# Two-layer trunk with LRU, retention and attention mixers and a feed-forward

A Trainium2 kernel in Tile, and a series of changes to it. Each change is traced through the code, then its result is given.

The kernel keeps eight 128 x 640 activation chunks `x` in SBUF and runs two layers over them, each a gated feed-forward, a normalised mixer stage (convolution with a gated recurrence, retention, two attentions) and a second gated feed-forward. Large products are done on TensorE as three matmuls of high and low F32R halves (`mm3`), with weights fetched into "wide" slots by `take` and split by ScalarE and VectorE. Inside `mixers`, each part is a Python generator, and the string `ORDER` fixes the order in which their steps are written into the program. Tile orders engines by the data they share; tiles of one tag share a fixed number of slots, taken at first write in code order. PSUM has two tags, `S` (two banks each) and `M` (one bank each), whose counts are reset by `banks(2, 4)` at the `|` in `ORDER`.

## The inputs

The reference program's inputs, by name, type and shape:

~~~text
x_prompt: float32 [1, 128, 1024]
x_sample: float32 [1, 512, 1024]
cache_a_k: float32 [1, 2, 256, 2, 64]
cache_a_v: float32 [1, 2, 256, 2, 64]
cache_b_k: float32 [1, 2, 256, 2, 64]
cache_b_v: float32 [1, 2, 256, 2, 64]
state_c: float32 [1, 2, 2, 256]
state_d: float32 [1, 2, 2, 4, 64, 64]
c: float32 [1, 1024]
c_ctx: float32 [1024]
norm1_g: float32 [2, 1024]
norm2_g: float32 [2, 1024]
norm3_g: float32 [2, 1024]
w_mod: float32 [2, 1024, 9216]
b_mod: float32 [2, 9216]
ffn1_wg: float32 [2, 1024, 2816]
ffn1_wu: float32 [2, 1024, 2816]
ffn1_wd: float32 [2, 2816, 1024]
ffn2_wg: float32 [2, 1024, 2816]
ffn2_wu: float32 [2, 1024, 2816]
ffn2_wd: float32 [2, 2816, 1024]
w_in: float32 [2, 1024, 2560]
w_out: float32 [2, 1024, 1024]
a_qn: float32 [2, 64]
a_kn: float32 [2, 64]
a_sink: float32 [2, 4]
b_qn: float32 [2, 64]
b_kn: float32 [2, 64]
c_conv_w: float32 [2, 4, 256]
c_conv_b: float32 [2, 256]
c_wa: float32 [2, 2, 4, 64, 64]
c_ba: float32 [2, 2, 256]
c_wx: float32 [2, 2, 4, 64, 64]
c_bx: float32 [2, 2, 256]
c_lambda: float32 [2, 2, 256]
d_theta: float32 [2, 2, 4]
d_norm_g: float32 [2, 256]
~~~

## The kernel

This version passes the check below. Parts that the changes do not touch are left out, as marked.

~~~python
import concourse.bass as bass
import concourse.tile as tile
from concourse import mybir
F32 = mybir.dt.float32
F32R = mybir.dt.float32r
BF = mybir.dt.bfloat16
AF = mybir.ActivationFunctionType
OP = mybir.AluOpType
AX = mybir.AxisListType.X
L = 2
T = 640
CTX = 128
KC = 8
FF = 22
PARTS = ((0, 4), (4, 8), (8, 12), (12, 16), (16, 19), (19, 22))
PLAIN = ((5, 4), (4, 3))
ONPOOL = (1, 1)
SUMS = (2, 1)
CONSTS = 4
NMOD = ((48, 40), (40, 0))
AHEAD = 2
DEEP = 7
TICKS = (3.0, 0.3, 0.8, 1.0)
HALF = ((320, 640), (0, 320))
EPS = 1e-6
SLOT = 648
NSLOT = 41
NTHIN = 14
NALT = 5
NWIDE = 15
NLAST = (6, 3)
LEAD = 1
APART = (0, 6, 7)
SUM_AT = 50
BC_AT = 80
SUM1 = 1
BC1 = 4
ORDER = (
    "CaCCCCvLvrLarvvvLLLbsLvpLrprbrssrqsrsrLsptrsLpppqLp|!sputpLsptcqpcmccpMmqMmmcqtMmMmmqmMMmmqMqMcmcqMm"
    "MuqmmqqccMMMmmmucMmMnnnuNcNNnnNnMNnnMNNmMncNncnnNNcnnNnNmnNNNMnNnNNnMccnMNNN",) * L
def segs(a, b):
    out = []
    if a < CTX:
        out.append((a, min(b, CTX), 1))
    if b > CTX:
        out.append((max(a, CTX), b, 0))
    return out
def trunk(tc, A, O):
    nc = tc.nc
    V, S, G, PE, D = nc.vector, nc.scalar, nc.gpsimd, nc.tensor, nc.sync
    from contextlib import ExitStack, nullcontext
    with ExitStack() as es:
        cp = es.enter_context(tc.tile_pool(name="const", bufs=1))
        lp = es.enter_context(tc.tile_pool(name="layer", bufs=1))
        wp = es.enter_context(tc.tile_pool(name="work", bufs=NSLOT))
        pp = es.enter_context(tc.tile_pool(name="wide", bufs=NWIDE))
        sm = es.enter_context(tc.tile_pool(name="small", bufs=4))
        psum = {}
        def banks(two, one):
            if psum:
                psum["cm"].__exit__(None, None, None)
            psum["cm"] = tc.tile_pool(name="psum", bufs=1, space=bass.MemoryType.PSUM, reuse_waits="tile")
            psum.update(pool=psum["cm"].__enter__(), two=two, one=one)
        banks(3, 2)
        alt = {}
        def other():
            if alt:
                alt["cm"].__exit__(None, None, None)
            alt["cm"] = tc.tile_pool(name="alt", bufs=1, reuse_waits="tile")
            alt.update(pool=alt["cm"].__enter__(), n=0)
        def slot(name, dt=F32, w=SLOT):
            return wp.tile([128, w], dt, tag="w", name=name)
        def thin(name, w):
            return alt["pool"].tile([128, w], F32, tag="t", name=name, bufs=NTHIN)
        def tslot(name):
            alt["n"] += 1
            if alt["n"] > NALT:
                return slot(name, F32R, T)
            return alt["pool"].tile([128, T], F32R, tag="T", name=name, bufs=NALT)
        def wide(name, w=1024, dt=F32):
            return pp.tile([128, w], dt, tag="wide", name=name)
        def small(name, w, p=128):
            return sm.tile([p, w], F32, tag=name, name=name)
        def psS(name):
            return psum["pool"].tile([128, 1024], F32, tag="S", name=name, bufs=psum["two"])
        def psM(name):
            return psum["pool"].tile([128, 512], F32, tag="M", name=name, bufs=psum["one"])
        def load(name, w, src=None, dt=F32, pool=None, p=128):
            t = (pool or cp).tile([p, w], dt, name=name, tag=name)
            D.dma_start(out=t, in_=A[name] if src is None else src)
            return t
        def bcast(name, w, off=0, pool=None, tag=None):
            t = (pool or cp).tile([128, w], F32, name=tag or name, tag=tag or name)
            src = A[name]
            D.dma_start(out=t, in_=bass.AP(tensor=src.tensor, offset=src.offset + off, ap=[[0, 128], [1, w]]))
            return t
# ... lines 97 to 100 left out
        x = [cp.tile([128, T], F32, name=f"x{d}") for d in range(KC)]
# ... lines 102 to 107 left out
        ng32 = cp.tile([128, L * 24], F32, name="ng32")
        nb1 = cp.tile([128, KC], F32, name="nb1")
        ones = cp.tile([128, 1], F32, name="ones")
        V.memset(ones, 1.0)
        neghalf = cp.tile([128, 16], F32, name="neghalf")
# ... lines 113 to 119 left out
        def fetch(upto):
            while state["raw"] <= min(upto, len(raws) - 1):
                i = state["raw"]
                ap, n = raws[i]
                raw = wide("raw")
                dst = raw[:, :n]
                if len(ap.shape) == 3:
                    dst = dst.rearrange("p (a b) -> p a b", a=ap.shape[1])
                elif len(ap.shape) == 4:
                    dst = dst.rearrange("p (a b c) -> p a b c", a=ap.shape[1], b=ap.shape[2])
                D.dma_start(out=dst, in_=ap)
                tiles[i] = raw
                state["raw"] += 1
        def parts(src, n):
            if n <= 512:
                t = wide("wp", dt=F32R)
                hi, lo = t[:, :n], t[:, 512:512 + n]
            else:
                hi, lo = wide("whi", dt=F32R)[:, :n], wide("wlo", dt=F32R)[:, :n]
            def go():
                S.activation(hi, src, AF.Copy)
                V.tensor_sub(lo, src, hi.bitcast(F32))
            if state["hold"] is None:
                go()
            else:
                state["hold"].append(go)
            return hi, lo
        def take(ahead=2, deep=0):
            i = state["taken"]
            state["taken"] += 1
            while state["ready"] <= min(i + ahead, len(items) - 1):
                r, make = items[state["ready"]]
                fetch(r)
                fetched[state["ready"]] = make()
                state["ready"] += 1
            fetch(items[min(i + ahead + deep, len(items) - 1)][0])
            return fetched.pop(i)
        def plain(ap, n):
            raws.append((ap, n))
            r = len(raws) - 1
            items.append((r, lambda: parts(tiles.pop(r)[:, :n], n)))
        def halved(ap, n):
            raws.append((ap, 2 * n))
            r = len(raws) - 1
            items.append((r, lambda: parts(tiles[r][:, :n], n)))
            items.append((r, lambda: parts(tiles.pop(r)[:, n:2 * n], n)))
# ... lines 166 to 170 left out
            def a11():
                st["g"] = tiles.pop(r - 1)
                return parts(st["g"][:, :512], 512)
            def s1():
                st["u"] = u = tiles.pop(r)
                st["s"] = wide("ws")
                V.tensor_add(st["s"][:, :512], u[:, :512], u[:, 512:])
                return parts(st["s"][:, :512], 512)
            def s2():
                V.tensor_sub(st["s"][:, 512:], st["s"][:, :512], st["g"][:, :512])
                return parts(st["s"][:, 512:], 512)
            def s4():
                st["s4"] = wide("ws")
                V.tensor_sub(st["s4"][:, :512], st["g"][:, 512:], st["s"][:, 512:])
                return parts(st["s4"][:, :512], 512)
            def s3():
                V.tensor_sub(st["s4"][:, 512:], st["g"][:, :512], st["u"][:, :512])
                return parts(st["s4"][:, 512:], 512)
# ... lines 189 to 223 left out
        plan()
        def mm3(out, wh, wl, xh, xl, first, last, more=False):
            PE.matmul(out, wh, xh, start=first, stop=False, skip_group_check=more)
            PE.matmul(out, wh, xl, start=False, stop=False, skip_group_check=more)
            mark["pe"] = PE.matmul(out, wl, xh, start=False, stop=last, skip_group_check=more)
        def split(src, name, w=T):
            h = slot(name + "h", F32R, w)
            l = slot(name + "l", F32R, w)
            S.activation(h, src, AF.Copy)
            V.tensor_sub(l, src, h.bitcast(F32))
            return h, l
# ... lines 235 to 237 left out
        def mod_step(n=1):
            while n > 0 and modpos["i"] < len(modq):
                modq[modpos["i"]]()
                modpos["i"] += 1
                n -= 1
        def mod_until(key):
            while key not in modt:
                mod_step()
        cond = {}
        def load_cond():
            for c in range(2):
                t = wide("cond", 1024)
                src = A["cond"]
                D.dma_start(out=t, in_=bass.AP(tensor=src.tensor, offset=src.offset + c * 1024, ap=[[0, 128], [1, 1024]]))
                S.activation(t, t, AF.Silu)
                cond[c] = t
        def mod_row(l, g, k, c):
            if (l, g) not in modraw:
                modraw[(l, g)] = sm.tile([128, 2, KC], F32, tag="modraw", name="modraw", bufs=3)
            if c == 0:
                modraw["w"] = wide("wm")
                D.dma_start(out=modraw["w"], in_=A["wmod"][l, g * 8 + k])
            junk = slot("junk", BF, 1024)
            V.scalar_tensor_tensor(junk, modraw["w"], 1.0, cond[c], OP.mult, OP.mult,
                                   accum_out=modraw[(l, g)][:, c, k:k + 1])
        def mod_tick(l, g, k, c):
            def go():
                mod_row(l, g, k, c)
                if k == KC - 1 and c == 1:
                    mod_post(l, g, 0, KC)
            return go
        early = {}
        def after_start(n=""):
            st = ExitStack()
            for m in ("dma", "act" + n, "dve" + n):
                st.enter_context(tc.issue_after(mark[m].ins))
            return st
        def mod_load(k):
            early[k] = []
            for g in range(2):
                for i in range(2):
                    w = slot("wm", F32, 512)
                    mark["dma"] = D.dma_start(out=w, in_=A["wm0"][g * 8 + k, :, 512 * i:512 * i + 512])
                    early[k].append(w)
# ... lines 282 to 297 left out
        def mod_post(l, g, k0, k1, raw=None):
            if k0 == 0:
                modfin[(l, g)] = cp.tile([128, 2, KC], F32, name=f"mod{g}", tag=f"mod{g}", bufs=1)
# ... lines 301 to 328 left out
        def sumsq(d, a, b, apart):
            sq = nst.setdefault("sq", {})
            if d in apart and d not in sq:
                sq[d] = slot("sq", F32, T)
            if d in apart:
                S.activation(sq[d][:, a:b], x[d][:, a:b], AF.Square)
            else:
                t = slot("sqt", F32, T)
                S.activation(t[:, a:b], x[d][:, a:b], AF.Square)
                mark["sum"] = V.tensor_add(sq[0][:, a:b], sq[0][:, a:b], t[:, a:b])
# ... lines 339 to 352 left out
        def norm_bcast(half, p=None):
            r = nst[half]
            p = psM("nbc") if p is None else p
            for j in range(4):
                PE.transpose(p[:, 80 * j:80 * j + 80], r[:80, j:j + 1].to_broadcast([80, 128]), idn[:80, :80])
            nst[("b", half)] = p
        def norm_t(half, k, sc, t=None):
            a, b = HALF[half]
            p = nst[("b", half)]
            t = slot("nt", F32, T) if t is None else t
            for s0, s1, c in segs(a, b):
                V.scalar_tensor_tensor(t[:, s0:s1], x[k][:, s0:s1], sc[:, c, k:k + 1], p[:, s0 - a:s1 - a],
                                       OP.mult, OP.mult)
            return t
        def norm_h(half, k, h, t, sh, keep=False):
            a, b = HALF[half]
            if k not in h:
# ... lines 370 to 402 left out
        def quarters(h, q):
            for j, t4 in enumerate(q["t4"]):
                th, tl = h[j]
                S.activation(th[:, 320:], t4[:, 320:], AF.Copy)
                V.tensor_sub(tl[:, 320:], t4[:, 320:], th[:, 320:].bitcast(F32))
            one, two = slice(0, 320), slice(320, 640)
            cut = lambda t, c: (t[0][:, c], t[1][:, c])
            return {"11": [cut(h[j], one) for j in range(4)], "21": [cut(h[j + 4], one) for j in range(4)],
                    "22": [cut(h[j + 4], two) for j in range(4)], "t1": [cut(q["t12"][j], one) for j in range(4)],
                    "t2": [cut(q["t12"][j], two) for j in range(4)], "t4": [cut(h[j], two) for j in range(4)],
                    "t3": [cut(q["t3"][j // 2], (one, two)[j % 2]) for j in range(4)]}
        def gemm(out, unit, xs, a, b, off=0, nk=KC, ks=None, base=0):
            wh, wl = unit
            for k in range(nk) if ks is None else ks:
                w0 = off + k * 128
                xh, xl = xs[k]
                mm3(out[:, a - base:b - base], wh[:, w0:w0 + 128], wl[:, w0:w0 + 128], xh[:, a:b], xl[:, a:b], k == 0, k == nk - 1)
# ... lines 420 to 480 left out
        def ffn(l, w, nxt, nmod):
# ... lines 482 to 486 left out
            def tick(kind):
                acc[0] += TICKS[kind]
                if not cond or nmod == 0:
                    return
                if acc[1] is None:
                    acc[1] = acc[0] - TICKS[kind]
                    acc.append(modpos["i"])
                want = acc[2] + int(2 * nmod * min(1.0, (acc[0] - acc[1]) / (total - acc[1]) + 1e-9))
                mod_step(want - modpos["i"])
# ... lines 496 to 499 left out
            def strassen(q):
                X = psS("x")[:, :320]
                Y = psM("y")[:, :320]
                Z = psM("z")[:, :320]
# ... lines 504 to 533 left out
            for pi, (k0, k1) in enumerate(PARTS):
# ... lines 535 to 576 left out
                for _ in down(KC, 1, k1 - k0, hid, range(k0, k1), gate, end and nxt, n=NLAST[0]):
                    if not end:
                        tick(2)
        def down(nd, per, nk, xs, ks, gate, final=False, halves=False, n=0):
            def evac(d, pv, a, b, base=0):
                for s0, s1, c in segs(a, b):
                    V.scalar_tensor_tensor(x[d][:, s0:s1], pv[:, s0 - base:s1 - base], gate[:, c, d:d + 1], x[d][:, s0:s1],
                                           OP.mult, OP.add)
                if final:
                    sumsq(d, a, b, APART)
# ... lines 587 to 626 left out
        C = {}
        def mixer_consts():
            rcos = load("rcos", 256)
            rsin = load("rsin", 256)
            masks = load("masks", 256, dt=BF)
            idb = cp.tile([128, 128], BF, name="idb")
            V.tensor_copy(idb, idn)
            blk2 = load("blk2", 2)
            ccol = load("ccol", L * 40)
            scol = load("scol", 2)
            sink = bcast("sink", L * 4)
            negsink = cp.tile([128, L * 4], F32, name="negsink")
            V.tensor_scalar(negsink, sink, -1.0, None, OP.mult)
            stc = cp.tile([128, L, 2, 2], F32, name="stc")
            temps = wide("temps")
            used = [0]
            def tiny(name, w):
                if name in ("lru_n", "lru_p", "lg", "nlg", "kdec", "dgain8"):
                    return cp.tile([128, w], F32, name=name)
                used[0] += w
                return temps[:, used[0] - w:used[0]]
            def atanh2(z, w, nm):
                z2 = tiny(nm + "z2", w)
                V.tensor_mul(z2, z, z)
                r = tiny(nm + "r", w)
                V.memset(r, 2.0 / 17.0)
                for k in range(7, -1, -1):
                    V.tensor_mul(r, r, z2)
                    V.tensor_scalar(r, r, 2.0 / (2 * k + 1), None, OP.add)
                V.tensor_mul(r, r, z)
                return r
            yield
            ebase = tiny("ebase", 24)
            V.memset(ebase, 2.718281828459045)
            lam = ccol[:, 28 * L:32 * L]
            w = 4 * L
            nlam = tiny("nlam", w)
            V.tensor_scalar(nlam, lam, -1.0, None, OP.mult)
            sp_e = tiny("sp_e", w)
            V.tensor_tensor(sp_e, nlam, lam, op=OP.min)
            G.tensor_tensor(sp_e, ebase[:, :w], sp_e, op=OP.pow)
            yield
            sp_z = tiny("sp_z", w)
            V.tensor_scalar(sp_z, sp_e, 2.0, None, OP.add)
            V.reciprocal(sp_z, sp_z)
# ... lines 672 to 674 left out
            V.tensor_add(sp, sp, nlam)
            lru_n = tiny("lru_n", w)
            V.tensor_scalar(lru_n, sp, -8.0, None, OP.mult)
            lru_p = tiny("lru_p", w)
            V.tensor_scalar(lru_p, sp, 8.0, None, OP.mult)
            yield
            wl_ = 12 * L
            th = load("theta", wl_)
            lg_e = tiny("lg_e", wl_)
            G.tensor_tensor(lg_e, ebase[:, :wl_], th, op=OP.pow)
            yield
            lg_m = tiny("lg_m", wl_)
            V.tensor_scalar(lg_m, lg_e, 0.5, None, OP.is_le)
            lg_z = tiny("lg_z", wl_)
            V.tensor_scalar(lg_z, lg_e, 0.5, None, OP.min)
            lg_d = tiny("lg_d", wl_)
            V.tensor_scalar(lg_d, lg_z, -1.0, 2.0, OP.mult, OP.add)
            V.reciprocal(lg_d, lg_d)
            V.tensor_mul(lg_z, lg_z, lg_d)
            yield
            lg_s = atanh2(lg_z, wl_, "lg")
            yield
            lg_l = tiny("lg_l", wl_)
            V.tensor_scalar(lg_l, lg_e, -1.0, 1.0, OP.mult, OP.add)
            V.tensor_scalar(lg_e, lg_m, -0.5, 1.0, OP.mult, OP.add)
            lg_q = tiny("lg_q", wl_)
            V.tensor_tensor(lg_q, lg_l, lg_e, op=OP.min)
            S.activation(lg_l, lg_q, AF.Ln)
            yield
            V.tensor_mul(lg_s, lg_s, lg_m)
            V.tensor_scalar(lg_m, lg_m, -1.0, 1.0, OP.mult, OP.add)
            V.tensor_mul(lg_l, lg_l, lg_m)
            lg = tiny("lg", wl_)
            V.tensor_sub(lg, lg_l, lg_s)
            nlg = tiny("nlg", wl_)
            V.tensor_scalar(nlg, lg, -1.0, None, OP.mult)
            yield
            kd_x = tiny("kd_x", 8 * L)
            for l in range(L):
                V.tensor_scalar(kd_x[:, 8 * l:8 * l + 4], lg[:, 12 * l:12 * l + 4], scol[:, 1:2], None, OP.mult)
                V.tensor_scalar(kd_x[:, 8 * l + 4:8 * l + 8], lg[:, 12 * l + 4:12 * l + 8], scol[:, 0:1], None, OP.mult)
            kdec = tiny("kdec", 8 * L)
            G.tensor_tensor(kdec, ebase[:, :8 * L], kd_x, op=OP.pow)
            dgain = ccol[:, 38 * L:40 * L]
            dgain8 = tiny("dgain8", 2 * L)
            V.tensor_scalar(dgain8, dgain, 8.0, None, OP.mult)
            C.update(rcos=rcos, rsin=rsin, masks=masks, idb=idb, blk2=blk2, ccol=ccol, sink=sink, negsink=negsink, stc=stc, lru_n=lru_n, lru_p=lru_p, lg=lg, nlg=nlg, kdec=kdec, dgain8=dgain8)
        def mixers(l):
            rcos, rsin, masks, idb, blk2, ccol, sink, negsink, stc, lru_n, lru_p, lg, nlg, kdec, dgain8 = [C[n] for n in "rcos rsin masks idb blk2 ccol sink negsink stc lru_n lru_p lg nlg kdec dgain8".split()]
            cc = ccol
            CW = lambda j, c: cc[:, l * 10 + c * 5 + j:l * 10 + c * 5 + j + 1]
            o1 = 10 * L
            BA = lambda d, c: cc[:, o1 + l * 4 + d * 2 + c:o1 + l * 4 + d * 2 + c + 1]
            o2 = 14 * L
            BX = lambda d, c: cc[:, o2 + l * 4 + d * 2 + c:o2 + l * 4 + d * 2 + c + 1]
            o3 = 18 * L
            H0 = lambda d, c: cc[:, o3 + l * 4 + d * 2 + c:o3 + l * 4 + d * 2 + c + 1]
            o4 = 22 * L
            DG = lambda c: dgain8[:, l * 2 + c:l * 2 + c + 1]
            SN = lambda d, c: lru_n[:, l * 4 + d * 2 + c:l * 4 + d * 2 + c + 1]
            SPc = lambda d, c: lru_p[:, l * 4 + d * 2 + c:l * 4 + d * 2 + c + 1]
            wg = wide("wg", 1024).rearrange("p (a b) -> p a b", a=8)
            D.dma_start(out=wg, in_=A["wgate"][l])
            s0 = lp.tile([128, 2, 2, 64], F32, name="s0")
            D.dma_start(out=s0, in_=A["s0"][l])
            mixed = {}
            other()
            h, (v0, v1, vcx), _ = first(l, 1)
            sg = []
            for v in (v0, v1):
                t = slot("sg", F32, T)
                S.activation(t, v, AF.Silu)
                sg.append(t)
            def tchunk(name):
                u = take()
                v = psS(name)[:, 192:832]
                for a, b in HALF:
                    gemm(v, u, h, a, b)
                return v
            ys = []
            def conv(v, c):
# ... lines 756 to 758 left out
                G.memset(xp[:, 645:646], 0.0)
                S.activation(xp[:, 2:130], v[:, 0:128], AF.Copy)
                S.activation(xp[:, 133:645], v[:, 128:640], AF.Copy)
                y = slot("y")
                V.tensor_scalar(y[:, :643], xp[:, 2:645], CW(2, c), CW(4, c), OP.mult, OP.add)
# ... lines 764 to 768 left out
            def gates(c):
                y = ys[c]
                out = []
                for d in range(2):
                    for ax in range(2):
                        p = psS("gate")[:, 190:833]
                        wgt = wg[:, (d * 2 + ax) * 2 + c, :]
                        PE.matmul(p[:, 0:322], wgt, y[:, 0:322], start=True, stop=True)
                        PE.matmul(p[:, 322:643], wgt, y[:, 322:643], start=True, stop=True)
                        t = slot("ri")
                        act["sig"] = S.activation(t[:, :643], p, AF.Sigmoid, bias=BA(d, c) if ax == 0 else BX(d, c))
                        out.append(t)
                return out
            def gelu_in(v):
                x2 = slot("x2", F32, T)
                cy = slot("cy", F32, T)
                S.activation(x2, v, AF.Square)
                S.activation(cy, v, AF.Copy)
                V.tensor_scalar(x2, x2, 0.044715, 1.0, OP.mult, OP.add)
                G.tensor_mul(x2, x2, cy)
                return x2, cy
            cys, gts = [], []
            def branch():
                conv(tchunk("cx"), 1)
                yield
                for c in range(2):
                    cys.append(gelu_in(tchunk("cy")))
                    yield
                    gts.append(gates(c))
                    yield
            def behind(name):
                return tc.issue_after(act[name].ins) if name in act else nullcontext()
            def lru():
                hs = {}
# ... lines 803 to 873 left out
            def dvalues():
                us = [take(2), take(1)]
                for c in range(2):
                    dvn[c] = slot("dvn", F32, T)
                yield
                for b in range(5):
                    p = nat_block(us, b, 4, 256)
                    for c in range(2):
                        S.activation(dvn[c][:, b * 128:b * 128 + 128], p[:, c * 128:c * 128 + 128], AF.Copy)
                    yield
# ... lines 884 to 894 left out
            def retention(c):
# ... lines 896 to 912 left out
                for d in range(2):
                    for hh in range(2):
                        r0 = hh * 64
                        PE.matmul(o[r0:r0 + 64, :], s0[r0:r0 + 64, d, c, :], qd[c][d][r0:r0 + 64, :],
                                  start=d == 0, stop=False)
                kh, kl = kT[c]
                qh, ql = qT[c]
                def scores(j):
                    p = psS("rs")
                    for hh in range(2):
                        r0 = slice(hh * 64, hh * 64 + 64)
                        ks = slice(128 + j * 128, 256 + j * 128)
                        mm3(p[:, hh * 512:hh * 512 + 512], kh[r0, ks], kl[r0, ks], qh[r0, 128:640], ql[r0, 128:640],
                            True, True)
                    pm = []
                    for hh in range(2):
                        t = slot("pm", F32, 512)
                        V.tensor_mul(t, p[:, hh * 512:hh * 512 + 512], tts[hh][:, 384 - 128 * j:896 - 128 * j])
                        pm.append(t)
                    return pm
                def pv(j, pm):
                    for hh in range(2):
                        PE.matmul(o[hh * 64:hh * 64 + 64, :], dv(j + 1)[:, hh * 64:hh * 64 + 64],
                                  pm[hh], start=False, stop=j == 3)
                pm = scores(0)
                yield
# ... lines 939 to 944 left out
                for hh in range(2):
                    r0 = slice(hh * 64, hh * 64 + 64)
                    mm3(p[:, hh * 512:hh * 512 + 128], kh[r0, 0:128], kl[r0, 0:128], qh[r0, 0:128], ql[r0, 0:128],
                        True, True)
                pmc = thin("pmc", 256)
                for hh in range(2):
                    V.tensor_mul(pmc[:, hh * 128:hh * 128 + 128], p[:, hh * 512:hh * 512 + 128], tts[hh][:, 384:512])
                pv(3, pm)
                ob = slot("ro", F32, T)
                S.activation(ob[:, 128:640], o, AF.Copy)
                yield
                oc = psM("roc")
                for hh in range(2):
                    PE.matmul(oc[hh * 64:hh * 64 + 64, :128], dv(0)[:, hh * 64:hh * 64 + 64],
                              pmc[:, hh * 128:hh * 128 + 128], start=True, stop=True)
                S.activation(ob[:, 0:128], oc[:, :128], AF.Copy)
                sq = slot("rsq", F32, T)
                S.activation(sq, ob, AF.Square)
                pk = psM("kt")
                PE.transpose(pk[:, :128], kc[c], idn)
                kd = thin("kd", 256)
                for d in range(2):
                    for hh in range(2):
                        V.tensor_scalar(kd[:, (d * 2 + hh) * 64:(d * 2 + hh) * 64 + 64], pk[:, hh * 64:hh * 64 + 64],
                                        kdec[:, 8 * l + d * 4 + 2 * c + hh:8 * l + d * 4 + 2 * c + hh + 1], None, OP.mult)
                yield
                pst = psM("st")
                for d in range(2):
                    for hh in range(2):
                        i = d * 2 + hh
                        PE.matmul(pst[:64, i * 64:i * 64 + 64], kd[:, i * 64:i * 64 + 64],
                                  dv(0)[:, hh * 64:hh * 64 + 64], start=True, stop=True)
                so = thin("so", 256)
                S.activation(so[:64], pst[:64, :256], AF.Copy)
                D.dma_start(out=O["std"][l, c], in_=so[:64])
                pn = psM("rn")
                for b in range(5):
                    PE.matmul(pn[:, 2 * b:2 * b + 2], sq[:, b * 128:b * 128 + 128], blk2, start=True, stop=True)
                ss = small("rss", 10)
                V.tensor_scalar(ss, pn[:, :10], 64.0 * EPS, None, OP.add)
                rr = small("rrr", 10)
                G.tensor_tensor(rr, ss, neghalf[:, :10], op=OP.pow)
                yield
                pb = psS("rb")
                for b in range(5):
                    for hh in range(2):
                        PE.matmul(pb[hh * 64:hh * 64 + 64, b * 128:b * 128 + 128],
                                  rr[:, 2 * b + hh:2 * b + hh + 1].to_broadcast([128, 64]), idn, start=True, stop=True)
                V.scalar_tensor_tensor(ob, ob, DG(c), pb[:, :640], OP.mult, OP.mult)
                G.tensor_mul(ob, ob, sg[c])
                mixed[6 + c] = split(ob, "mx")
                yield
            att = {}
            def qkv(m):
                gain = slot("gain", F32, 384)
                gsrc = A["gain"]
                D.dma_start(out=gain, in_=bass.AP(tensor=gsrc.tensor, offset=gsrc.offset + l * 768 + m * 384,
                                                  ap=[[0, 128], [1, 384]]))
                V.tensor_scalar(gain, gain, 8.0, None, OP.mult)
                vn = slot("vn", F32, T)
                qk = [slot("qkh", F32R, T) for _ in range(3)], [slot("qkl", F32R, T) for _ in range(3)]
                att[m] = (qk, vn)
                ready = trs.setdefault(m, [])
                def tr(tiles, blocks, chunks):
                    for i_, c in enumerate(chunks):
                        p = psM("tr")
                        t0, n = blocks[0] * 128, len(blocks) * 128
                        for i, b in enumerate(blocks):
                            PE.transpose(p[:, i * 128:i * 128 + 128], tiles[b][:, i_ * 128:i_ * 128 + 128], idn)
                        S.activation(qk[0][c][:, t0:t0 + n], p[:, :n], AF.Copy)
                        V.tensor_sub(qk[1][c][:, t0:t0 + n], p[:, :n], qk[0][c][:, t0:t0 + n].bitcast(F32))
                for pas in range(2):
                    nh, chunks, g0 = ((2, (2,), 256), (4, (0, 1), 0))[pas]
                    nw = nh * 64
                    us = [take(2), take(1)]
                    yield
                    tiles = {}
                    for b in range(5):
                        p = nat_block(us, b, 4, 256)
                        sq = thin("qsq", 256)
                        q = thin("q", 256)
                        S.activation(q[:, :nw], p[:, :nw], AF.Copy)
                        S.activation(sq[:, :nw], p[:, :nw], AF.Square)
                        if pas == 0:
                            S.activation(vn[:, b * 128:b * 128 + 128], p[:, 128:256], AF.Copy)
                        ss = small("qss", 4)
                        V.tensor_reduce(ss[:, :nh], sq[:, :nw].rearrange("p (h d) -> p h d", h=nh), AX, OP.add)
                        V.tensor_scalar(ss[:, :nh], ss[:, :nh], 64.0 * EPS, None, OP.add)
                        rr = small("qrr", 4)
                        G.tensor_tensor(rr[:, :nh], ss[:, :nh], neghalf[:, :nh], op=OP.pow)
                        q3 = q[:, :nw].rearrange("p (h d) -> p h d", h=nh)
                        V.tensor_mul(q3, q3,
                                     rr[:, :nh].unsqueeze(2).to_broadcast([128, nh, 64]))
                        G.tensor_mul(q[:, :nw], q[:, :nw], gain[:, g0:g0 + nw])
                        if b == 0:
                            if pas == 0:
                                D.dma_start(out=O["kv"][l, 2 * m], in_=q[:, 0:128])
                                D.dma_start(out=O["kv"][l, 2 * m + 1], in_=vn[:, 0:128])
                        else:
                            n = b - 1
                            r = thin("r", 256)
                            r4 = r[:, :nw].rearrange("p (h a d) -> p h a d", h=nh, a=4)
                            q4 = q[:, :nw].rearrange("p (h a d) -> p h a d", h=nh, a=4)
                            sn = rsin[:, n * 64:n * 64 + 64].rearrange("p (a d) -> p a d", a=4)
                            for a in range(2):
                                V.tensor_mul(r4[:, :, a::2, :], q4[:, :, 1 - a::2, :],
                                             sn[:, None, a::2, :].to_broadcast([128, nh, 2, 16]))
                            cs = rcos[:, None, n * 64:n * 64 + 64].to_broadcast([128, nh, 64])
                            G.tensor_mul(q3, q3, cs)
                            V.tensor_add(q[:, :nw], q[:, :nw], r[:, :nw])
                        tiles[b] = q
                        if b == 0:
                            ready.append(lambda t=tiles, c=chunks: tr(t, (0,), c))
                        if b == 4:
                            ready.append(lambda t=tiles, c=chunks: tr(t, (1, 2, 3, 4), c))
                        yield
            trs = {}
            def qktr(m):
                for i in range(4):
                    trs[m][i]()
                    yield
            cache = {}
            def load_cache():
                ck = slot("ck", F32, 512)
                D.dma_start(out=ck, in_=A["ck"][l])
                cv = slot("cv", F32, 512)
                D.dma_start(out=cv, in_=A["cv"][l])
                cache["k"], cache["v"] = split(ck, "ck", 512), cv
            def attention(m):
                (qkh, qkl), vn = att[m]
                (ckh, ckl), cv = cache["k"], cache["v"]
                for g in range(2):
                    if (2 * m + g) not in mixed:
                        mixed[2 * m + g] = (slot("mxh", F32R, T), slot("mxl", F32R, T))
                items = []
                for b in range(5):
                    for g in range(2):
                        for kv in range(2):
                            items.append((b, g, kv))
                def scores(b, g, kv):
                    r = slice(kv * 64, kv * 64 + 64)
                    qh, ql = qkh[g][r, b * 128:b * 128 + 128], qkl[g][r, b * 128:b * 128 + 128]
                    p = psS("sc")
                    if b == 0:
                        mm3(p[:, 512:640], qh, ql, qkh[2][r, 0:128], qkl[2][r, 0:128], True, True)
                        lo, hi = 512, 640
                        vs = [vn[:, 0:128]]
                    else:
                        n = b - 1
                        mm3(p[:, 256:512], qh, ql, ckh[r, m * 256:m * 256 + 256], ckl[r, m * 256:m * 256 + 256], True, True)
                        n0, n1 = (max(0, n - 1), min(4, n + 2)) if m == 0 else (0, 4)
                        w = (n1 - n0) * 128
                        k0 = 128 + n0 * 128
                        band = [(n - 1, 0), (n + 1, 1)] if m == 0 else []
                        band = [(j, i) for j, i in band if n0 <= j < n1]
                        mm3(p[:, 512:512 + w], qh, ql, qkh[2][r, k0:k0 + w], qkl[2][r, k0:k0 + w], True, not band)
                        for e, (j, i) in enumerate(band):
                            c0 = 512 + (j - n0) * 128
                            PE.matmul(p[:, c0:c0 + 128], idb, masks[:, i * 128:i * 128 + 128], start=False,
                                      stop=e == len(band) - 1)
                        lo, hi = 256, 512 + w
                        vs = [cv[:, m * 256 + i * 128:m * 256 + i * 128 + 128] for i in range(2)]
                        vs += [vn[:, 128 + j * 128:256 + j * 128] for j in range(n0, n1)]
                    w = hi - lo
                    mx = small("mx", 1)
                    V.tensor_reduce(mx, p[:, lo:hi], AX, OP.max)
                    nm = small("nm", 1)
                    if m == 0:
                        si = l * 4 + g * 2 + kv
                        V.tensor_scalar(nm, mx, -0.125, negsink[:, si:si + 1], OP.mult, OP.min)
                    else:
                        V.tensor_scalar(nm, mx, -0.125, None, OP.mult)
                    P = wide("P", 768)
                    sums = small("sum", 1)
                    S.activation(P[:, :w], p[:, lo:hi], AF.Exp, bias=nm, scale=0.125, accum_out=sums)
                    if m == 0:
                        es_ = small("esink", 1)
                        S.activation(es_, sink[:, si:si + 1], AF.Exp, bias=nm)
                        V.tensor_add(sums, sums, es_)
                    rc = small("rc", 1)
                    V.reciprocal(rc, sums)
                    V.tensor_scalar(P[:, :w], P[:, :w], rc, None, OP.mult)
                    return P, w, vs
                def trans(P, w):
                    t = wide("PT", 768)
                    h = (w // 128 + 1) // 2 * 128
                    for a0, a1 in ((0, h), (h, w)):
                        if a1 > a0:
                            p = psM("pt")
                            for c0 in range(a0, a1, 128):
                                PE.transpose(p[:, c0 - a0:c0 - a0 + 128], P[:, c0:c0 + 128], idn)
                            S.activation(t[:, a0:a1], p[:, :a1 - a0], AF.Copy)
                    return t
                def pv(b, g, pts, vs):
                    o = psM("ao")
                    nb = len(vs)
                    for i in range(nb):
                        for kv in range(2):
                            PE.matmul(o[kv * 64:kv * 64 + 64, :128], vs[i][:, kv * 64:kv * 64 + 64],
                                      pts[kv][:, i * 128:i * 128 + 128], start=i == 0, stop=i == nb - 1)
                    mh, ml = mixed[2 * m + g]
                    t0 = b * 128
                    S.activation(mh[:, t0:t0 + 128], o[:, :128], AF.Copy)
                    V.tensor_sub(ml[:, t0:t0 + 128], o[:, :128], mh[:, t0:t0 + 128].bitcast(F32))
                q = []
                def ahead():
                    for it in items:
                        q.append(scores(*it))
                        yield
                def behind():
                    pts = {}
                    ready = None
                    for b, g, kv in items:
                        P, w, vs = q.pop(0)
                        pts[kv] = trans(P, w)
                        if ready:
                            pv(*ready)
                            ready = None
                        if kv == 1:
                            ready = (b, g, (pts[0], pts[1]), vs)
                            pts = {}
# ... lines 1166 to 1170 left out
            def att_step(m, i):
                if m not in attm:
                    attm[m] = attention(m)
                yield from attm[m][i]
            mod_until((l, 5))
            g2 = modt[(l, 5)]
            streams = {"C": branch(), "L": lru(), "a": dproj(0), "b": dproj(1), "v": dvalues(),
                       "r": retention(0), "s": retention(1), "p": qkv(0), "q": qkv(1), "t": qktr(0), "u": qktr(1),
                       "m": att_step(0, 0), "M": att_step(0, 1), "n": att_step(1, 0), "N": att_step(1, 1),
                       "c": down(KC, 2, 4, mixed, (4, 5, 6, 7), g2, halves=True)}
            for t in ORDER[l]:
                if t == "!":
                    load_cache()
                elif t == "|":
                    banks(2, 4)
                else:
                    next(streams[t])
            for g in streams.values():
# ... lines 1189 to 1220 left out
def _layout(inp):
# ... lines 1222 to 1234 left out
    def cols(w):
        l, k, n = w.shape
        return w.reshape(l, 8, 128, n // 128, 128).transpose(0, 3, 2, 1, 4).reshape(l, n // 128, 128, 1024)
# ... lines 1238 to 1244 left out
    def dn(w):
        return w.reshape(L, 22, 128, 8, 128).transpose(0, 3, 2, 1, 4).reshape(L, 8, 128, 22 * 128)
# ... lines 1247 to 1253 left out
    def nat(cols_, kper):
        m = w[:, :, cols_]
        n = m.shape[-1]
        return m.reshape(L, 8 // kper, kper, 128, n).transpose(0, 1, 3, 2, 4).reshape(L, 8 // kper, 128, kper * n)
# ... lines 1258 to 1270 left out
    col = np.tile(np.arange(64), 8).astype(f)
# ... lines 1272 to 1290 left out
    def pc(v):
        return v.reshape(-1, 128).T
# ... lines 1293 to 1312 left out
    a["gain"] = asc(np.stack([np.concatenate([np.tile(g[p + "_qn"], (1, 4)), np.tile(g[p + "_kn"], (1, 2))], 1)
# ... lines 1314 to 1319 left out
_OUTS = {"y": (8, 128, 640), "kv": (L, 4, 128, 128), "stc": (128, L, 2, 2), "std": (L, 2, 64, 256)}
def kernel(**inputs):
# ... lines 1322 to 1326 left out
    A = {k[3:]: nc.dram_tensor(k, v.shape, mybir.dt.from_np(v.dtype), kind="ExternalInput").ap()
         for k, v in arrays.items()}
    O = {k: nc.dram_tensor("out_" + k, s, F32, kind="ExternalOutput").ap() for k, s in _OUTS.items()}
# ... lines 1330 to 1341 left out
~~~

## The check

Each version is built for the chip and then run in the instruction-level simulator with its race detector on. The run must end, and the outputs must be finite and agree with the reference within bounds. A version can fail by a data race (a PSUM bank conflict among them), a semaphore race, a deadlock, NaN or inf, wrong values, a read of memory that it has not written, or a refusal by the build. The simulator fills memory that was never written with NaN and refuses most reads of bytes that still belong to an earlier tile. Tile gives a tile its slot at its first write; tiles of one tag take their slots in the order in which the code first writes them, while other ready work may be reordered; a deadlock over slots is found when the kernel is built.

## Change 1, to the kernel above

~~~diff
--- before.py
+++ after.py
@@ -22,6 +22,7 @@
 DEEP = 7
 TICKS = (3.0, 0.3, 0.8, 1.0)
 HALF = ((320, 640), (0, 320))
+ROWS = (slice(0, 64), slice(64, 128))
 EPS = 1e-6
 SLOT = 648
 NSLOT = 41
@@ -36,8 +37,8 @@
 SUM1 = 1
 BC1 = 4
 ORDER = (
-    "CaCCCCvLvrLarvvvLLLbsLvpLrprbrssrqsrsrLsptrsLpppqLp|!sputpLsptcqpcmccpMmqMmmcqtMmMmmqmMMmmqMqMcmcqMm"
-    "MuqmmqqccMMMmmmucMmMnnnuNcNNnnNnMNnnMNNmMncNncnnNNcnnNnNmnNNNMnNnNNnMccnMNNN",) * L
+    "CaCCCCvLvrLarvvvLLLbsLvpLrprbrssrqsrsrLsptrsLpppqLp|spqtpqLsptqpqpqtq!mqmqmqMmqMmuMmcMmMmuMmMmcMmuMm"
+    "cMmMmuMmMmcMmMmcMmMmcMnMncMMnNncNnNncNnNncNnNncNnNncNnNncNnNncNnNncNnNncNNNN",) * L
 def segs(a, b):
     out = []
     if a < CTX:
@@ -1002,17 +1003,29 @@
                                                   ap=[[0, 128], [1, 384]]))
                 V.tensor_scalar(gain, gain, 8.0, None, OP.mult)
                 vn = slot("vn", F32, T)
-                qk = [slot("qkh", F32R, T) for _ in range(3)], [slot("qkl", F32R, T) for _ in range(3)]
-                att[m] = (qk, vn)
+                qs, ks = [], []
+                att[m] = (qs, ks, vn)
                 ready = trs.setdefault(m, [])
                 def tr(tiles, blocks, chunks):
-                    for i_, c in enumerate(chunks):
+                    t0, n = blocks[0] * 128, len(blocks) * 128
+                    c = slice(t0, t0 + n)
+                    if len(chunks) == 1 and not ks:
+                        ks.extend((slot("kkh", F32R, T), slot("kkl", F32R, T)) for _ in ROWS)
+                    if len(chunks) == 2 and not qs:
+                        qs.extend([slot("q2", F32R, T) for _ in ROWS] for _ in range(2))
+                    for i_ in range(2):
                         p = psM("tr")
-                        t0, n = blocks[0] * 128, len(blocks) * 128
                         for i, b in enumerate(blocks):
                             PE.transpose(p[:, i * 128:i * 128 + 128], tiles[b][:, i_ * 128:i_ * 128 + 128], idn)
-                        S.activation(qk[0][c][:, t0:t0 + n], p[:, :n], AF.Copy)
-                        V.tensor_sub(qk[1][c][:, t0:t0 + n], p[:, :n], qk[0][c][:, t0:t0 + n].bitcast(F32))
+                        if len(chunks) == 1:
+                            hi, lo = ks[i_]
+                            S.activation(hi[:, c], p[:, :n], AF.Copy)
+                            V.tensor_sub(lo[:, c], p[:, :n], hi[:, c].bitcast(F32))
+                        else:
+                            for kv in range(2):
+                                t, r, o = qs[i_][kv], ROWS[kv], ROWS[1 - kv]
+                                S.activation(t[r, c], p[r, :n], AF.Copy)
+                                V.tensor_sub(t[o, c], p[r, :n], t[r, c].bitcast(F32))
                 for pas in range(2):
                     nh, chunks, g0 = ((2, (2,), 256), (4, (0, 1), 0))[pas]
                     nw = nh * 64
@@ -1065,14 +1078,18 @@
                     yield
             cache = {}
             def load_cache():
-                ck = slot("ck", F32, 512)
-                D.dma_start(out=ck, in_=A["ck"][l])
+                cache["k"] = []
+                for kv in range(2):
+                    ck = wide("ck", 512)
+                    for r in ROWS:
+                        D.dma_start(out=ck[r], in_=A["ck"][l][ROWS[kv]])
+                    cache["k"].append(parts(ck, 512))
                 cv = slot("cv", F32, 512)
                 D.dma_start(out=cv, in_=A["cv"][l])
-                cache["k"], cache["v"] = split(ck, "ck", 512), cv
+                cache["v"] = cv
             def attention(m):
-                (qkh, qkl), vn = att[m]
-                (ckh, ckl), cv = cache["k"], cache["v"]
+                qs, ks, vn = att[m]
+                cv = cache["v"]
                 for g in range(2):
                     if (2 * m + g) not in mixed:
                         mixed[2 * m + g] = (slot("mxh", F32R, T), slot("mxl", F32R, T))
@@ -1082,22 +1099,24 @@
                         for kv in range(2):
                             items.append((b, g, kv))
                 def scores(b, g, kv):
-                    r = slice(kv * 64, kv * 64 + 64)
-                    qh, ql = qkh[g][r, b * 128:b * 128 + 128], qkl[g][r, b * 128:b * 128 + 128]
+                    q2 = qs[g][kv][:, b * 128:b * 128 + 128]
+                    def mm2(out, keys, c, last=True):
+                        PE.matmul(out, q2, keys[0][:, c], start=True, stop=False)
+                        PE.matmul(out, q2, keys[1][:, c], start=False, stop=last)
                     p = psS("sc")
                     if b == 0:
-                        mm3(p[:, 512:640], qh, ql, qkh[2][r, 0:128], qkl[2][r, 0:128], True, True)
+                        mm2(p[:, 512:640], ks[kv], slice(0, 128))
                         lo, hi = 512, 640
                         vs = [vn[:, 0:128]]
                     else:
                         n = b - 1
-                        mm3(p[:, 256:512], qh, ql, ckh[r, m * 256:m * 256 + 256], ckl[r, m * 256:m * 256 + 256], True, True)
+                        mm2(p[:, 256:512], cache["k"][kv], slice(m * 256, m * 256 + 256))
                         n0, n1 = (max(0, n - 1), min(4, n + 2)) if m == 0 else (0, 4)
                         w = (n1 - n0) * 128
                         k0 = 128 + n0 * 128
                         band = [(n - 1, 0), (n + 1, 1)] if m == 0 else []
                         band = [(j, i) for j, i in band if n0 <= j < n1]
-                        mm3(p[:, 512:512 + w], qh, ql, qkh[2][r, k0:k0 + w], qkl[2][r, k0:k0 + w], True, not band)
+                        mm2(p[:, 512:512 + w], ks[kv], slice(k0, k0 + w), not band)
                         for e, (j, i) in enumerate(band):
                             c0 = 512 + (j - n0) * 128
                             PE.matmul(p[:, c0:c0 + 128], idb, masks[:, i * 128:i * 128 + 128], start=False,
~~~

This change stacks each query's high and low parts in one `q2` tile, scores it against duplicated keys with two matmuls, puts the cached keys in `wide` tiles and rewrites `ORDER`. Two things are to be checked: whether every column of `tiles[b]` that `tr` transposes in the key pass has been written, and whether the "wide" slots suffice while `cache["k"]` stays held through attention.

In the key pass `nh` is 2 and `nw` is 128. `thin("q", 256)` has 256 columns, but `S.activation(q[:, :nw], p[:, :nw], AF.Copy)`, the gain multiply and the rotation write `q[:, :128]` only. The new `tr` runs `for i_ in range(2)` whatever `chunks` holds, so at `i_ = 1` it transposes columns 128 to 255 of `tiles[b]`, which no line writes. The simulator has NaN there. At the first `t` step, block 0, the second `tr` tile is NaN in all 128 x 128 elements, and `ks[1]` copies it.

A second fault stands behind it: at `i_ = 0` the block holds head 0 in rows 0-63 and head 1 in rows 64-127, while `q2` contracts all 128 rows against one head. The NaN comes first, because `tr` precedes any score.

`parts(ck, 512)` packs both halves into one `wp` tile, so `cache["k"]` keeps two of fifteen `wide` slots. Three weight units take six, and three `P` with three `PT` take six: fourteen, which suffices.

Verdict: it produces NaN or inf.

Result: the version produced NaN or inf.

~~~text
NonfiniteError: tr_6623 has 16384 nan elements, 100%
~~~

## Change 2, to the kernel above

~~~diff
--- before.py
+++ after.py
@@ -1051,7 +1051,18 @@
                                              sn[:, None, a::2, :].to_broadcast([128, nh, 2, 16]))
                             cs = rcos[:, None, n * 64:n * 64 + 64].to_broadcast([128, nh, 64])
                             G.tensor_mul(q3, q3, cs)
-                            V.tensor_add(q[:, :nw], q[:, :nw], r[:, :nw])
+                            if pas == 1:
+                                V.tensor_add(q, q, r)
+                        if pas == 0:
+                            twice = thin("qq", 256)
+                            q4, r4 = (t[:, :128].rearrange("p (h d) -> p h d", h=2)[:, :, None, :].to_broadcast([128, 2, 2, 64])
+                                      for t in (q, q if b == 0 else r))
+                            out = twice.rearrange("p (h c d) -> p h c d", h=2, c=2)
+                            if b == 0:
+                                S.activation(out, q4, AF.Copy)
+                            else:
+                                V.tensor_add(out, q4, r4)
+                            q = twice
                         tiles[b] = q
                         if b == 0:
                             ready.append(lambda t=tiles, c=chunks: tr(t, (0,), c))
~~~

This change makes the key pass of `qkv` write each head's 64 columns twice into a new thin tile `twice`, which then replaces `q` in `tiles[b]`. Two things are to be checked: whether the 128 columns that the unchanged `tr` transposes hold both key heads in the rows `scores` reads, and whether the 14 thin slots cover the extra tile per block.

`out` views `twice` as `p (h c d)`, so columns 0-63 and 64-127 both receive key head 0, and columns 128-255 receive head 1 twice. `tr` still loops over `chunks`, which is `(2,)` in the key pass, so `i_` is only 0 and it transposes columns 0-127. Both row halves of `qk[0][2]` and `qk[1][2]` therefore hold head 0, and head 1 is never transposed.

`scores` takes `r = slice(kv * 64, kv * 64 + 64)` and reads `qkh[2][r, ...]`. For `kv = 1` it scores the query against head 0's new keys, while the cached keys and `vs` are those of head 1. Half of all items in both attentions get wrong softmax weights; `x` carries the error into layer 1's keys, values and states and into the final outputs.

Each block still leaves one waiting thin tile, `twice` in place of `q`. Under `ORDER` seven wait at the peak, just before the fourth `t`; `qsq`, `q` and `r` of the current block make ten. The 14 slots suffice, and the values are wrong.

Verdict: it gives wrong values.

Result: the version gave wrong values.

~~~text
output 0 (1, 128, 1024): relative error 5.173e-02 (under 2e-2 is asked for); farthest at (0, 109, 38): -45.84478759765625 for -29.861793518066406
output 1 (1, 512, 1024): relative error 1.039e-01 (under 2e-2 is asked for); farthest at (0, 203, 234): 68.6550064086914 for 26.746780395507812
output 2 (1, 2, 128, 2, 64): relative error 2.363e-02 (under 2e-2 is asked for); farthest at (0, 1, 85, 0, 11): 1.3700852394104004 for -0.010305049829185009
output 3 (1, 2, 128, 2, 64): relative error 2.352e-02 (under 2e-2 is asked for); farthest at (0, 1, 1, 1, 24): -0.5189120173454285 for -0.6879445910453796
output 4 (1, 2, 128, 2, 64): relative error 2.355e-02 (under 2e-2 is asked for); farthest at (0, 1, 125, 0, 15): 13.741477966308594 for 15.175697326660156
[cut]
~~~

## Change 3, to the kernel above

~~~diff
--- before.py
+++ after.py
@@ -716,11 +716,11 @@
             kdec = tiny("kdec", 8 * L)
             G.tensor_tensor(kdec, ebase[:, :8 * L], kd_x, op=OP.pow)
             dgain = ccol[:, 38 * L:40 * L]
-            dgain8 = tiny("dgain8", 2 * L)
-            V.tensor_scalar(dgain8, dgain, 8.0, None, OP.mult)
-            C.update(rcos=rcos, rsin=rsin, masks=masks, idb=idb, blk2=blk2, ccol=ccol, sink=sink, negsink=negsink, stc=stc, lru_n=lru_n, lru_p=lru_p, lg=lg, nlg=nlg, kdec=kdec, dgain8=dgain8)
+            dgain4 = tiny("dgain4", 2 * L)
+            V.tensor_scalar(dgain4, dgain, 4.0, None, OP.mult)
+            C.update(rcos=rcos, rsin=rsin, masks=masks, idb=idb, blk2=blk2, ccol=ccol, sink=sink, negsink=negsink, stc=stc, lru_n=lru_n, lru_p=lru_p, lg=lg, nlg=nlg, kdec=kdec, dgain4=dgain4)
         def mixers(l):
-            rcos, rsin, masks, idb, blk2, ccol, sink, negsink, stc, lru_n, lru_p, lg, nlg, kdec, dgain8 = [C[n] for n in "rcos rsin masks idb blk2 ccol sink negsink stc lru_n lru_p lg nlg kdec dgain8".split()]
+            rcos, rsin, masks, idb, blk2, ccol, sink, negsink, stc, lru_n, lru_p, lg, nlg, kdec, dgain4 = [C[n] for n in "rcos rsin masks idb blk2 ccol sink negsink stc lru_n lru_p lg nlg kdec dgain4".split()]
             cc = ccol
             CW = lambda j, c: cc[:, l * 10 + c * 5 + j:l * 10 + c * 5 + j + 1]
             o1 = 10 * L
@@ -730,7 +730,7 @@
             o3 = 18 * L
             H0 = lambda d, c: cc[:, o3 + l * 4 + d * 2 + c:o3 + l * 4 + d * 2 + c + 1]
             o4 = 22 * L
-            DG = lambda c: dgain8[:, l * 2 + c:l * 2 + c + 1]
+            DG = lambda c: dgain4[:, l * 2 + c:l * 2 + c + 1]
             SN = lambda d, c: lru_n[:, l * 4 + d * 2 + c:l * 4 + d * 2 + c + 1]
             SPc = lambda d, c: lru_p[:, l * 4 + d * 2 + c:l * 4 + d * 2 + c + 1]
             wg = wide("wg", 1024).rearrange("p (a b) -> p a b", a=8)
~~~

This change renames `dgain8` to `dgain4` and scales the retention gain by 4 instead of 8. Two things are to be checked: whether the factor 4 in `DG(c)` matches the normalisation that `rr` applies to `ob`, and whether `dgain4`, whose name is not in the list in `tiny`, can live in `temps` until the last layer's `retention` without exhausting the "wide" slots.

In `retention`, `ss` is the sum of squares in `pn` plus `64.0 * EPS`, and `rr` raises it to the power in `neghalf`. The sum over a head's 64 rows is not divided by 64, as `64.0 * EPS` shows, so `rr` is the inverse root of 64 times (mean + EPS): one eighth of the RMS normaliser. `DG(c)` must supply the missing 8, just as `V.tensor_scalar(gain, gain, 8.0, None, OP.mult)` supplies it beside the same `64.0 * EPS` in `qkv`. With `dgain4` the line that multiplies `ob` by `DG(c)` and `pb[:, :640]` gives exactly half. The product with `sg[c]` keeps that half, so `mixed[6]` and `mixed[7]` are halved in both layers. `c` adds them into `x`, which spoils layer 1's keys, values and states and the final outputs.

`dgain4` is absent from the tuple in `tiny`, so it is a slice of `temps`. `used[0]` only grows, so no other slice overlaps it. `temps` keeps one `wide` slot until layer 1's `retention`, leaving fourteen; this shifts when tiles get slots, not what `DG` reads. The factor is what fails.

Verdict: it gives wrong values.

Result: the version gave wrong values.

~~~text
output 0 (1, 128, 1024): relative error 5.613e-01 (under 2e-2 is asked for); farthest at (0, 43, 5): 31.70743179321289 for 158.1893310546875
output 1 (1, 512, 1024): relative error 5.834e-01 (under 2e-2 is asked for); farthest at (0, 409, 234): -142.82891845703125 for 33.58268356323242
output 2 (1, 2, 128, 2, 64): relative error 2.858e-01 (under 2e-2 is asked for); farthest at (0, 1, 89, 0, 20): 9.735920906066895 for -8.21709156036377
output 3 (1, 2, 128, 2, 64): relative error 2.829e-01 (under 2e-2 is asked for); farthest at (0, 1, 69, 1, 48): 0.1593402624130249 for -2.0474534034729004
output 4 (1, 2, 128, 2, 64): relative error 2.832e-01 (under 2e-2 is asked for); farthest at (0, 1, 17, 0, 18): 8.644042015075684 for -6.527304172515869
[cut]
~~~

## Change 4, to the kernel above

~~~diff
--- before.py
+++ after.py
@@ -22,12 +22,13 @@
 DEEP = 7
 TICKS = (3.0, 0.3, 0.8, 1.0)
 HALF = ((320, 640), (0, 320))
+ROWS = (slice(0, 64), slice(64, 128))
 EPS = 1e-6
 SLOT = 648
 NSLOT = 41
-NTHIN = 14
+NTHIN = 18
 NALT = 5
-NWIDE = 15
+NWIDE = 14
 NLAST = (6, 3)
 LEAD = 1
 APART = (0, 6, 7)
@@ -1002,17 +1003,26 @@
                                                   ap=[[0, 128], [1, 384]]))
                 V.tensor_scalar(gain, gain, 8.0, None, OP.mult)
                 vn = slot("vn", F32, T)
-                qk = [slot("qkh", F32R, T) for _ in range(3)], [slot("qkl", F32R, T) for _ in range(3)]
-                att[m] = (qk, vn)
+                qs = [[slot("q2", F32R, T) for _ in ROWS] for _ in range(2)]
+                ks = [(slot("kkh", F32R, T), slot("kkl", F32R, T)) for _ in ROWS]
+                att[m] = (qs, ks, vn)
                 ready = trs.setdefault(m, [])
                 def tr(tiles, blocks, chunks):
-                    for i_, c in enumerate(chunks):
+                    t0, n = blocks[0] * 128, len(blocks) * 128
+                    c = slice(t0, t0 + n)
+                    for i_ in range(2):
                         p = psM("tr")
-                        t0, n = blocks[0] * 128, len(blocks) * 128
                         for i, b in enumerate(blocks):
                             PE.transpose(p[:, i * 128:i * 128 + 128], tiles[b][:, i_ * 128:i_ * 128 + 128], idn)
-                        S.activation(qk[0][c][:, t0:t0 + n], p[:, :n], AF.Copy)
-                        V.tensor_sub(qk[1][c][:, t0:t0 + n], p[:, :n], qk[0][c][:, t0:t0 + n].bitcast(F32))
+                        if len(chunks) == 1:
+                            hi, lo = ks[i_]
+                            S.activation(hi[:, c], p[:, :n], AF.Copy)
+                            V.tensor_sub(lo[:, c], p[:, :n], hi[:, c].bitcast(F32))
+                        else:
+                            for kv in range(2):
+                                t, r, o = qs[i_][kv], ROWS[kv], ROWS[1 - kv]
+                                S.activation(t[r, c], p[r, :n], AF.Copy)
+                                V.tensor_sub(t[o, c], p[r, :n], t[r, c].bitcast(F32))
                 for pas in range(2):
                     nh, chunks, g0 = ((2, (2,), 256), (4, (0, 1), 0))[pas]
                     nw = nh * 64
@@ -1051,7 +1061,18 @@
                                              sn[:, None, a::2, :].to_broadcast([128, nh, 2, 16]))
                             cs = rcos[:, None, n * 64:n * 64 + 64].to_broadcast([128, nh, 64])
                             G.tensor_mul(q3, q3, cs)
-                            V.tensor_add(q[:, :nw], q[:, :nw], r[:, :nw])
+                            if pas == 1:
+                                V.tensor_add(q, q, r)
+                        if pas == 0:
+                            twice = thin("qq", 256)
+                            q4, r4 = (t[:, :128].rearrange("p (h d) -> p h d", h=2)[:, :, None, :].to_broadcast([128, 2, 2, 64])
+                                      for t in (q, q if b == 0 else r))
+                            out = twice.rearrange("p (h c d) -> p h c d", h=2, c=2)
+                            if b == 0:
+                                S.activation(out, q4, AF.Copy)
+                            else:
+                                V.tensor_add(out, q4, r4)
+                            q = twice
                         tiles[b] = q
                         if b == 0:
                             ready.append(lambda t=tiles, c=chunks: tr(t, (0,), c))
@@ -1065,14 +1086,18 @@
                     yield
             cache = {}
             def load_cache():
-                ck = slot("ck", F32, 512)
-                D.dma_start(out=ck, in_=A["ck"][l])
+                cache["k"] = []
+                for kv in range(2):
+                    ck = slot("ck", F32, 512)
+                    for r in ROWS:
+                        D.dma_start(out=ck[r], in_=A["ck"][l][ROWS[kv]])
+                    cache["k"].append(split(ck, "ck", 512))
                 cv = slot("cv", F32, 512)
                 D.dma_start(out=cv, in_=A["cv"][l])
-                cache["k"], cache["v"] = split(ck, "ck", 512), cv
+                cache["v"] = cv
             def attention(m):
-                (qkh, qkl), vn = att[m]
-                (ckh, ckl), cv = cache["k"], cache["v"]
+                qs, ks, vn = att[m]
+                cv = cache["v"]
                 for g in range(2):
                     if (2 * m + g) not in mixed:
                         mixed[2 * m + g] = (slot("mxh", F32R, T), slot("mxl", F32R, T))
@@ -1082,22 +1107,24 @@
                         for kv in range(2):
                             items.append((b, g, kv))
                 def scores(b, g, kv):
-                    r = slice(kv * 64, kv * 64 + 64)
-                    qh, ql = qkh[g][r, b * 128:b * 128 + 128], qkl[g][r, b * 128:b * 128 + 128]
+                    q2 = qs[g][kv][:, b * 128:b * 128 + 128]
+                    def mm2(out, keys, c, last=True):
+                        PE.matmul(out, q2, keys[0][:, c], start=True, stop=False)
+                        PE.matmul(out, q2, keys[1][:, c], start=False, stop=last)
                     p = psS("sc")
                     if b == 0:
-                        mm3(p[:, 512:640], qh, ql, qkh[2][r, 0:128], qkl[2][r, 0:128], True, True)
+                        mm2(p[:, 512:640], ks[kv], slice(0, 128))
                         lo, hi = 512, 640
                         vs = [vn[:, 0:128]]
                     else:
                         n = b - 1
-                        mm3(p[:, 256:512], qh, ql, ckh[r, m * 256:m * 256 + 256], ckl[r, m * 256:m * 256 + 256], True, True)
+                        mm2(p[:, 256:512], cache["k"][kv], slice(m * 256, m * 256 + 256))
                         n0, n1 = (max(0, n - 1), min(4, n + 2)) if m == 0 else (0, 4)
                         w = (n1 - n0) * 128
                         k0 = 128 + n0 * 128
                         band = [(n - 1, 0), (n + 1, 1)] if m == 0 else []
                         band = [(j, i) for j, i in band if n0 <= j < n1]
-                        mm3(p[:, 512:512 + w], qh, ql, qkh[2][r, k0:k0 + w], qkl[2][r, k0:k0 + w], True, not band)
+                        mm2(p[:, 512:512 + w], ks[kv], slice(k0, k0 + w), not band)
                         for e, (j, i) in enumerate(band):
                             c0 = 512 + (j - n0) * 128
                             PE.matmul(p[:, c0:c0 + 128], idb, masks[:, i * 128:i * 128 + 128], start=False,
~~~

This change stacks query parts in `q2`, duplicates new and cached keys, scores with two matmuls, and sets `NTHIN` to 18 and `NWIDE` to 14, leaving `ORDER` alone. Two things are to be checked: whether the 41 "w" slots cover the larger query, key and cache tiles with `load_cache` at its present place in `ORDER`, and whether 14 "wide" slots cover the weights, `P` and `PT` alive together.

At the second `s` after `"|!"`, `retention(1)` runs `split(ob, "mx")`. By then "w" holds eight pairs of `h` (16), the `kkh` and `kkl` tiles of both attentions, written by `t` and `u` (8), four cache halves and `cv` (5), two `gain`, two `vn`, `ob`, three earlier `mixed` pairs (6) and the new `mxh`. That is all 41; its `mxl` is the 42nd.

Nothing frees a slot. `ob` waits for the subtraction into that `mxl`. The `c` steps need `mixed[7]`, and the accumulators of two, each a 320-column half that fits one bank, fill two of four `M` slots. The next `t` writes `q2`, whose slots come after `mxl`, so its two `tr` tiles keep the other two. The first `m` reads `q2`, so tag `S` stops too. `p` and `q` cannot finish with `h`, nor attention with keys and cache. The circle closes.

For "wide", two units each of `p` and `q` and three from `c`'s `take` make fourteen halves, and `raw` makes fifteen against 14. The last `wlo` waits for the last use of a unit, by `p`, by `q` or by the fourth `c` step, and all of these are inside that circle.

Verdict: it deadlocks.

Result: the version deadlocked.

~~~text
DeadlockException: Deadlock detected!
Tile wlo_7086 (needed by I-7088, InstTensorTensor from kernel.py::142) is waiting for a slot of tag 'wide' of pool 'wide' (bufs=14); all of that tag's slots are held by raw_7083, whi_6373, whi_6379, whi_6508, whi_6852, whi_6858, whi_7079, whi_7085, wlo_6374, wlo_6380, wlo_6509, wlo_6853, wlo_6859, wlo_7080.
[cut]
~~~

## Change 5, to the kernel above

~~~diff
--- before.py
+++ after.py
@@ -22,6 +22,7 @@
 DEEP = 7
 TICKS = (3.0, 0.3, 0.8, 1.0)
 HALF = ((320, 640), (0, 320))
+ROWS = (slice(0, 64), slice(64, 128))
 EPS = 1e-6
 SLOT = 648
 NSLOT = 41
@@ -36,8 +37,8 @@
 SUM1 = 1
 BC1 = 4
 ORDER = (
-    "CaCCCCvLvrLarvvvLLLbsLvpLrprbrssrqsrsrLsptrsLpppqLp|!sputpLsptcqpcmccpMmqMmmcqtMmMmmqmMMmmqMqMcmcqMm"
-    "MuqmmqqccMMMmmmucMmMnnnuNcNNnnNnMNnnMNNmMncNncnnNNcnnNnNmnNNNMnNnNNnMccnMNNN",) * L
+    "CaCCCCvLvrLarvvvLLLbsLvpLrprbrssrqsrsrLsptrsLpppqLp|spqtpqLsptqpqpqtq!mqmqmqMmqMmuMmcMmMmuMmMmcMmuMm"
+    "cMmMmuMmMmcMmMmcMmMmcMnMncMMnNncNnNncNnNncNnNncNnNncNnNncNnNncNnNncNnNncNNNN",) * L
 def segs(a, b):
     out = []
     if a < CTX:
@@ -1002,17 +1003,26 @@
                                                   ap=[[0, 128], [1, 384]]))
                 V.tensor_scalar(gain, gain, 8.0, None, OP.mult)
                 vn = slot("vn", F32, T)
-                qk = [slot("qkh", F32R, T) for _ in range(3)], [slot("qkl", F32R, T) for _ in range(3)]
-                att[m] = (qk, vn)
+                qs = [[slot("q2", F32R, T) for _ in ROWS] for _ in range(2)]
+                ks = [(slot("kkh", F32R, T), slot("kkl", F32R, T)) for _ in ROWS]
+                att[m] = (qs, ks, vn)
                 ready = trs.setdefault(m, [])
                 def tr(tiles, blocks, chunks):
-                    for i_, c in enumerate(chunks):
+                    t0, n = blocks[0] * 128, len(blocks) * 128
+                    c = slice(t0, t0 + n)
+                    for i_ in range(2):
                         p = psM("tr")
-                        t0, n = blocks[0] * 128, len(blocks) * 128
                         for i, b in enumerate(blocks):
                             PE.transpose(p[:, i * 128:i * 128 + 128], tiles[b][:, i_ * 128:i_ * 128 + 128], idn)
-                        S.activation(qk[0][c][:, t0:t0 + n], p[:, :n], AF.Copy)
-                        V.tensor_sub(qk[1][c][:, t0:t0 + n], p[:, :n], qk[0][c][:, t0:t0 + n].bitcast(F32))
+                        if len(chunks) == 1:
+                            hi, lo = ks[i_]
+                            S.activation(hi[:, c], p[:, :n], AF.Copy)
+                            V.tensor_sub(lo[:, c], p[:, :n], hi[:, c].bitcast(F32))
+                        else:
+                            for kv in range(2):
+                                t, r, o = qs[i_][kv], ROWS[kv], ROWS[1 - kv]
+                                S.activation(t[r, c], p[r, :n], AF.Copy)
+                                V.tensor_sub(t[o, c], p[r, :n], t[r, c].bitcast(F32))
                 for pas in range(2):
                     nh, chunks, g0 = ((2, (2,), 256), (4, (0, 1), 0))[pas]
                     nw = nh * 64
@@ -1051,7 +1061,18 @@
                                              sn[:, None, a::2, :].to_broadcast([128, nh, 2, 16]))
                             cs = rcos[:, None, n * 64:n * 64 + 64].to_broadcast([128, nh, 64])
                             G.tensor_mul(q3, q3, cs)
-                            V.tensor_add(q[:, :nw], q[:, :nw], r[:, :nw])
+                            if pas == 1:
+                                V.tensor_add(q, q, r)
+                        if pas == 0:
+                            twice = thin("qq", 256)
+                            q4, r4 = (t[:, :128].rearrange("p (h d) -> p h d", h=2)[:, :, None, :].to_broadcast([128, 2, 2, 64])
+                                      for t in (q, q if b == 0 else r))
+                            out = twice.rearrange("p (h c d) -> p h c d", h=2, c=2)
+                            if b == 0:
+                                S.activation(out, q4, AF.Copy)
+                            else:
+                                V.tensor_add(out, q4, r4)
+                            q = twice
                         tiles[b] = q
                         if b == 0:
                             ready.append(lambda t=tiles, c=chunks: tr(t, (0,), c))
@@ -1065,14 +1086,18 @@
                     yield
             cache = {}
             def load_cache():
-                ck = slot("ck", F32, 512)
-                D.dma_start(out=ck, in_=A["ck"][l])
+                cache["k"] = []
+                for kv in range(2):
+                    ck = slot("ck", F32, 512)
+                    for r in ROWS:
+                        D.dma_start(out=ck[r], in_=A["ck"][l][ROWS[kv]])
+                    cache["k"].append(split(ck, "ck", 512))
                 cv = slot("cv", F32, 512)
                 D.dma_start(out=cv, in_=A["cv"][l])
-                cache["k"], cache["v"] = split(ck, "ck", 512), cv
+                cache["v"] = cv
             def attention(m):
-                (qkh, qkl), vn = att[m]
-                (ckh, ckl), cv = cache["k"], cache["v"]
+                qs, ks, vn = att[m]
+                cv = cache["v"]
                 for g in range(2):
                     if (2 * m + g) not in mixed:
                         mixed[2 * m + g] = (slot("mxh", F32R, T), slot("mxl", F32R, T))
@@ -1082,22 +1107,24 @@
                         for kv in range(2):
                             items.append((b, g, kv))
                 def scores(b, g, kv):
-                    r = slice(kv * 64, kv * 64 + 64)
-                    qh, ql = qkh[g][r, b * 128:b * 128 + 128], qkl[g][r, b * 128:b * 128 + 128]
+                    q2 = qs[g][kv][:, b * 128:b * 128 + 128]
+                    def mm2(out, keys, c, last=True):
+                        PE.matmul(out, q2, keys[0][:, c], start=True, stop=False)
+                        PE.matmul(out, q2, keys[1][:, c], start=False, stop=last)
                     p = psS("sc")
                     if b == 0:
-                        mm3(p[:, 512:640], qh, ql, qkh[2][r, 0:128], qkl[2][r, 0:128], True, True)
+                        mm2(p[:, 512:640], ks[kv], slice(0, 128))
                         lo, hi = 512, 640
                         vs = [vn[:, 0:128]]
                     else:
                         n = b - 1
-                        mm3(p[:, 256:512], qh, ql, ckh[r, m * 256:m * 256 + 256], ckl[r, m * 256:m * 256 + 256], True, True)
+                        mm2(p[:, 256:512], cache["k"][kv], slice(m * 256, m * 256 + 256))
                         n0, n1 = (max(0, n - 1), min(4, n + 2)) if m == 0 else (0, 4)
                         w = (n1 - n0) * 128
                         k0 = 128 + n0 * 128
                         band = [(n - 1, 0), (n + 1, 1)] if m == 0 else []
                         band = [(j, i) for j, i in band if n0 <= j < n1]
-                        mm3(p[:, 512:512 + w], qh, ql, qkh[2][r, k0:k0 + w], qkl[2][r, k0:k0 + w], True, not band)
+                        mm2(p[:, 512:512 + w], ks[kv], slice(k0, k0 + w), not band)
                         for e, (j, i) in enumerate(band):
                             c0 = 512 + (j - n0) * 128
                             PE.matmul(p[:, c0:c0 + 128], idb, masks[:, i * 128:i * 128 + 128], start=False,
~~~

This change stacks query parts in `q2`, duplicates new and cached keys, scores with two matmuls, and rewrites `ORDER` so that `load_cache` runs later. Two things are to be checked: whether the 41 "w" slots cover the query, key, cache, `mixed` and `h` tiles alive together under the new order, and whether the 14 thin slots cover `twice` and the `q` tiles that wait for `qktr`.

At `!`, "w" holds eight pairs of `h` (16), `mixed[4]` to `mixed[7]` (8), keys and `q2` of `attention(0)` (8), two `vn` and one `gain`, since the twelfth `p` is past: 35. No `u` has run, so the second attention's keys hold nothing. Four cache halves and `cv` make 40; each `ck` returns once split, so 41 is not exceeded. The twelfth `q` precedes the second `M`, and `mixed[0]` is first written at the third. That `q` releases `h` and `gain`: 23 remain. Keys and `q2` of the second attention (8) and `mixed[0]` to `mixed[3]` (8) bring 39 even with nothing freed. No circle forms there; in "wide", three `P`, three `PT` and three weight units need twelve of 15.

Thin tiles peak at the twelfth `q`: five `twice` and four `q` wait for `qktr(1)`, and `qsq`, `q` and `r` make twelve of 14. The twelfth `p` and sixth `q` reach eleven.

For the values, `twice` gives `ks[i_]` head `i_` in both row halves. `q2` has high in `ROWS[kv]` and low in the other, so two 128-row matmuls sum all four products.

Verdict: it passes the check.

Result: the version passed the check.
